# Stick-breaking attention: the causal mask moves from PE matmuls on the logits to GpSimd selects on the softplus terms and the weights

A Trainium2 kernel in raw Bass, reviewed for correctness before it was run.

## The reference

~~~python
import math
import jax, jax.numpy as jnp
from jax import lax
import numpy as np
D_MODEL = 2048
BATCH = 1
SEQ = 256
DEPTH = 1
CHUNK = 64
N_MIXERS = 2
EPS = 1e-6
GLA_HEADS = 4
GLA_KEY_WIDTH = D_MODEL // 2
GLA_VAL_WIDTH = D_MODEL
GLA_DK = GLA_KEY_WIDTH // GLA_HEADS
GLA_DV = GLA_VAL_WIDTH // GLA_HEADS
GLA_GATE_RANK = 16
GLA_GATE_TEMP = 16.0
GLA_IN_WIDTH = 2 * GLA_KEY_WIDTH + 2 * GLA_VAL_WIDTH + GLA_GATE_RANK
S5_WIDTH = D_MODEL // 2
S5_GROUP = 16
S5_GROUPS = S5_WIDTH // S5_GROUP
S5_STATE = 64
S5_DT_MIN = 1e-3
S5_DT_MAX = 1e-1
S5_EIG_CLIP = -1e-4
MLP_HIDDEN = 4 * D_MODEL
def _rmsnorm(x, g):
    xf = x.astype(jnp.float32)
    y = xf * lax.rsqrt(jnp.mean(xf * xf, axis=-1, keepdims=True) + EPS)
    return (y * g.astype(jnp.float32)).astype(x.dtype)
def _gla_mixer(h, w_in, w_gate_up, b_gate, o_norm, w_out):
    bsz, seq, _ = h.shape
    nc = seq // CHUNK
    proj = h @ w_in
    q, k, v, r, g_low = jnp.split(
        proj,
        [GLA_KEY_WIDTH, 2 * GLA_KEY_WIDTH, 2 * GLA_KEY_WIDTH + GLA_VAL_WIDTH,
         2 * GLA_KEY_WIDTH + 2 * GLA_VAL_WIDTH], axis=-1)
    log_a = jax.nn.log_sigmoid((g_low @ w_gate_up + b_gate).astype(jnp.float32)) / GLA_GATE_TEMP
    def to_chunks(t, dh):
        return t.reshape(bsz, nc, CHUNK, GLA_HEADS, dh).transpose(1, 0, 3, 2, 4).astype(jnp.float32)
    qc = to_chunks(q, GLA_DK) * (GLA_DK ** -0.5)
    kc = to_chunks(k, GLA_DK)
    vc = to_chunks(v, GLA_DV)
    ac = to_chunks(log_a, GLA_DK)
    cum = jnp.cumsum(ac, axis=3)
    total = cum[:, :, :, -1:, :]
    k_dec = kc * jnp.exp(total - cum)
    chunk_decay = jnp.exp(total[:, :, :, 0, :])
    def step(state, xs):
        q_c, k_c, v_c, d_c = xs
        state = d_c[..., None] * state + jnp.einsum('bhck,bhcv->bhkv', k_c, v_c)
        return state, jnp.einsum('bhck,bhkv->bhcv', q_c, state)
    s0 = jnp.zeros((bsz, GLA_HEADS, GLA_DK, GLA_DV), jnp.float32)
    _, o = lax.scan(step, s0, (qc, k_dec, vc, chunk_decay))
    o = o * lax.rsqrt(jnp.mean(o * o, axis=-1, keepdims=True) + EPS) * o_norm.astype(jnp.float32)
    o = o.transpose(1, 0, 3, 2, 4).reshape(bsz, seq, GLA_VAL_WIDTH).astype(h.dtype)
    return (o * jax.nn.silu(r)) @ w_out
def _s5_mixer(h, w_in, lam_re, lam_im, log_dt, b_re, b_im, c_re, c_im, d_skip, w_out):
    bsz, seq, _ = h.shape
    u = (h @ w_in).astype(jnp.float32)
    ug = u.reshape(bsz, seq, S5_GROUPS, S5_GROUP)
    lr = jnp.minimum(lam_re.astype(jnp.float32), S5_EIG_CLIP)
    li = lam_im.astype(jnp.float32)
    dt = jnp.exp(log_dt.astype(jnp.float32))[:, None]
    mag = jnp.exp(lr * dt)
    ang = li * dt
    ab_re = mag * jnp.cos(ang)
    ab_im = mag * jnp.sin(ang)
    den = lr * lr + li * li
    nr = ab_re - 1.0
    f_re = (nr * lr + ab_im * li) / den
    f_im = (ab_im * lr - nr * li) / den
    br = b_re.astype(jnp.float32)
    bi = b_im.astype(jnp.float32)
    bb_re = f_re[..., None] * br - f_im[..., None] * bi
    bb_im = f_re[..., None] * bi + f_im[..., None] * br
    bu_re = jnp.einsum('gnc,blgc->blgn', bb_re, ug)
    bu_im = jnp.einsum('gnc,blgc->blgn', bb_im, ug)
    a_re = jnp.broadcast_to(ab_re, bu_re.shape)
    a_im = jnp.broadcast_to(ab_im, bu_im.shape)
    def combine(e1, e2):
        a1r, a1i, b1r, b1i = e1
        a2r, a2i, b2r, b2i = e2
        return (a2r * a1r - a2i * a1i,
                a2r * a1i + a2i * a1r,
                a2r * b1r - a2i * b1i + b2r,
                a2r * b1i + a2i * b1r + b2i)
    _, _, x_re, x_im = lax.associative_scan(combine, (a_re, a_im, bu_re, bu_im), axis=1)
    y = (jnp.einsum('gcn,blgn->blgc', c_re.astype(jnp.float32), x_re)
         - jnp.einsum('gcn,blgn->blgc', c_im.astype(jnp.float32), x_im))
    y = y.reshape(bsz, seq, S5_WIDTH) + d_skip.astype(jnp.float32) * u
    y = jax.nn.gelu(y).astype(h.dtype)
    val, gate = jnp.split(y @ w_out, 2, axis=-1)
    return val * jax.nn.sigmoid(gate)
def _sq_relu_mlp(h, w_up, w_down):
    a = jax.nn.relu(h @ w_up)
    return (a * a) @ w_down
def first_inputs(seed: int = 0) -> dict:
    key = jax.random.key(seed)
    ks = jax.random.split(key, 24)
    n_gla = len(range(0, DEPTH, N_MIXERS))
    n_s5 = len(range(1, DEPTH, N_MIXERS))
    res_scale = (2 * DEPTH) ** -0.5
    def nrm(k, shape, scale):
        return jax.random.normal(k, shape, jnp.float32) * scale
    def gain(k, shape):
        return 1.0 + 0.02 * jax.random.normal(k, shape, jnp.float32)
    lam_im0 = math.pi * jnp.arange(S5_STATE, dtype=jnp.float32)
    return {
        'x': jax.random.normal(ks[0], (BATCH, SEQ, D_MODEL), jnp.float32),
        'gla_norm': gain(ks[1], (n_gla, D_MODEL)),
        'gla_w_in': nrm(ks[2], (n_gla, D_MODEL, GLA_IN_WIDTH), D_MODEL ** -0.5),
        'gla_w_gate_up': nrm(ks[3], (n_gla, GLA_GATE_RANK, GLA_KEY_WIDTH), GLA_GATE_RANK ** -0.5),
        'gla_b_gate': 1.0 + 0.1 * jax.random.normal(ks[4], (n_gla, GLA_KEY_WIDTH), jnp.float32),
        'gla_o_norm': gain(ks[5], (n_gla, GLA_DV)),
        'gla_w_out': nrm(ks[6], (n_gla, GLA_VAL_WIDTH, D_MODEL), GLA_VAL_WIDTH ** -0.5 * res_scale),
        's5_norm': gain(ks[7], (n_s5, D_MODEL)),
        's5_w_in': nrm(ks[8], (n_s5, D_MODEL, S5_WIDTH), D_MODEL ** -0.5),
        's5_lam_re': -0.5 + 0.01 * jax.random.normal(ks[9], (n_s5, S5_GROUPS, S5_STATE), jnp.float32),
        's5_lam_im': lam_im0 + 0.01 * jax.random.normal(ks[10], (n_s5, S5_GROUPS, S5_STATE), jnp.float32),
        's5_log_dt': jax.random.uniform(ks[11], (n_s5, S5_GROUPS), jnp.float32,
                                        minval=math.log(S5_DT_MIN), maxval=math.log(S5_DT_MAX)),
        's5_b_re': nrm(ks[12], (n_s5, S5_GROUPS, S5_STATE, S5_GROUP), (2 * S5_GROUP) ** -0.5),
        's5_b_im': nrm(ks[13], (n_s5, S5_GROUPS, S5_STATE, S5_GROUP), (2 * S5_GROUP) ** -0.5),
        's5_c_re': nrm(ks[14], (n_s5, S5_GROUPS, S5_GROUP, S5_STATE), (2 * S5_STATE) ** -0.5),
        's5_c_im': nrm(ks[15], (n_s5, S5_GROUPS, S5_GROUP, S5_STATE), (2 * S5_STATE) ** -0.5),
        's5_d': jax.random.normal(ks[16], (n_s5, S5_WIDTH), jnp.float32),
        's5_w_out': nrm(ks[17], (n_s5, S5_WIDTH, 2 * D_MODEL), S5_WIDTH ** -0.5 * res_scale),
        'mlp_norm': gain(ks[18], (DEPTH, D_MODEL)),
        'mlp_w_up': nrm(ks[19], (DEPTH, D_MODEL, MLP_HIDDEN), D_MODEL ** -0.5),
        'mlp_w_down': nrm(ks[20], (DEPTH, MLP_HIDDEN, D_MODEL), MLP_HIDDEN ** -0.5 * res_scale),
        'final_norm': gain(ks[21], (D_MODEL,)),
    }
def first_block(x, gla_norm, gla_w_in, gla_w_gate_up, gla_b_gate, gla_o_norm, gla_w_out,
              s5_norm, s5_w_in, s5_lam_re, s5_lam_im, s5_log_dt, s5_b_re, s5_b_im,
              s5_c_re, s5_c_im, s5_d, s5_w_out, mlp_norm, mlp_w_up, mlp_w_down, final_norm):
    h = x
    for i in range(DEPTH):
        j = i // N_MIXERS
        if i % N_MIXERS == 0:
            h = h + _gla_mixer(_rmsnorm(h, gla_norm[j]), gla_w_in[j], gla_w_gate_up[j],
                               gla_b_gate[j], gla_o_norm[j], gla_w_out[j])
        else:
            h = h + _s5_mixer(_rmsnorm(h, s5_norm[j]), s5_w_in[j], s5_lam_re[j], s5_lam_im[j],
                              s5_log_dt[j], s5_b_re[j], s5_b_im[j], s5_c_re[j], s5_c_im[j],
                              s5_d[j], s5_w_out[j])
        h = h + _sq_relu_mlp(_rmsnorm(h, mlp_norm[i]), mlp_w_up[i], mlp_w_down[i])
    return _rmsnorm(h, final_norm)
D_MIX = D_MODEL
SB_WIDTH = D_MIX // 2
LRU_WIDTH = D_MIX - SB_WIDTH
SB_HEAD_DIM = 128
SB_HEADS = SB_WIDTH // SB_HEAD_DIM
LRU_BLOCKS = 8
LRU_BLOCK_DIM = LRU_WIDTH // LRU_BLOCKS
CONV_WIDTH = 4
LRU_C = 8.0
Q_BLOCK = 128
D_IN = 4 * SB_WIDTH + 2 * LRU_WIDTH
def rmsnorm(x, gain):
    xf = x.astype(jnp.float32)
    y = xf * lax.rsqrt(jnp.mean(xf * xf, axis=-1, keepdims=True) + EPS)
    return (y * gain.astype(jnp.float32)).astype(x.dtype)
def stick_breaking_attention(q, k, v):
    B, H, S, Dh = q.shape
    n_blk = S // Q_BLOCK
    q_blocks = q.reshape(B, H, n_blk, Q_BLOCK, Dh).transpose(2, 0, 1, 3, 4)
    k_pos = jnp.arange(S, dtype=jnp.int32)
    scale = Dh ** -0.5
    def one_block(args):
        q_blk, blk = args
        z = jnp.einsum('bhqd,bhkd->bhqk', q_blk, k).astype(jnp.float32) * scale
        q_pos = blk * Q_BLOCK + jnp.arange(Q_BLOCK, dtype=jnp.int32)
        mask = k_pos[None, :] < q_pos[:, None]
        log_fail = jnp.where(mask, jax.nn.log_sigmoid(-z), 0.0)
        after = lax.cumsum(log_fail, axis=3, reverse=True) - log_fail
        log_w = jax.nn.log_sigmoid(z) + after
        w = jnp.where(mask, jnp.exp(log_w), 0.0)
        return jnp.einsum('bhqk,bhkd->bhqd', w.astype(v.dtype), v)
    out = lax.map(one_block, (q_blocks, jnp.arange(n_blk, dtype=jnp.int32)))
    return out.transpose(1, 2, 0, 3, 4).reshape(B, H, S, Dh)
def causal_depthwise_conv(x, w, b):
    S = x.shape[1]
    xp = jnp.pad(x, ((0, 0), (CONV_WIDTH - 1, 0), (0, 0)))
    out = xp[:, 0:S, :] * w[0]
    for i in range(1, CONV_WIDTH):
        out = out + xp[:, i:i + S, :] * w[i]
    return out + b
def rg_lru(x, w_a, b_a, w_x, b_x, lam):
    B, S, C = x.shape
    xb = x.reshape(B, S, LRU_BLOCKS, LRU_BLOCK_DIM)
    r = jax.nn.sigmoid(jnp.einsum('bsgi,gij->bsgj', xb, w_a).reshape(B, S, C) + b_a)
    i = jax.nn.sigmoid(jnp.einsum('bsgi,gij->bsgj', xb, w_x).reshape(B, S, C) + b_x)
    log_a = -LRU_C * r.astype(jnp.float32) * jax.nn.softplus(-lam.astype(jnp.float32))
    a = jnp.exp(log_a)
    u = jnp.sqrt(-jnp.expm1(2.0 * log_a)) * (i * x).astype(jnp.float32)
    def combine(left, right):
        a_l, b_l = left
        a_r, b_r = right
        return a_l * a_r, a_r * b_l + b_r
    _, h = lax.associative_scan(combine, (a, u), axis=1)
    return h.astype(x.dtype)
def second_inputs(seed: int = 0) -> dict:
    key = jax.random.key(seed)
    ks = jax.random.split(key, 14)
    L = DEPTH
    x = jax.random.normal(ks[0], (BATCH, SEQ, D_MODEL), jnp.float32)
    norm_gain = 1.0 + 0.02 * jax.random.normal(ks[1], (L, D_MODEL), jnp.float32)
    w_in = jax.random.normal(ks[2], (L, D_MODEL, D_IN), jnp.float32) * D_MODEL ** -0.5
    q_norm_gain = 1.0 + 0.02 * jax.random.normal(ks[3], (L, SB_HEAD_DIM), jnp.float32)
    k_norm_gain = 1.0 + 0.02 * jax.random.normal(ks[4], (L, SB_HEAD_DIM), jnp.float32)
    conv_w = jax.random.normal(ks[5], (L, CONV_WIDTH, LRU_WIDTH), jnp.float32) * CONV_WIDTH ** -0.5
    conv_b = 0.01 * jax.random.normal(ks[6], (L, LRU_WIDTH), jnp.float32)
    lru_w_a = jax.random.normal(ks[7], (L, LRU_BLOCKS, LRU_BLOCK_DIM, LRU_BLOCK_DIM), jnp.float32) * LRU_BLOCK_DIM ** -0.5
    lru_b_a = 0.01 * jax.random.normal(ks[8], (L, LRU_WIDTH), jnp.float32)
    lru_w_x = jax.random.normal(ks[9], (L, LRU_BLOCKS, LRU_BLOCK_DIM, LRU_BLOCK_DIM), jnp.float32) * LRU_BLOCK_DIM ** -0.5
    lru_b_x = 0.01 * jax.random.normal(ks[10], (L, LRU_WIDTH), jnp.float32)
    u = jax.random.uniform(ks[11], (L, LRU_WIDTH), jnp.float32, minval=0.9, maxval=0.999)
    s = u ** (1.0 / LRU_C)
    lru_lambda = jnp.log(s) - jnp.log1p(-s)
    w_out = jax.random.normal(ks[12], (L, D_MIX, D_MODEL), jnp.float32) * D_MIX ** -0.5
    return {"x": x, "norm_gain": norm_gain, "w_in": w_in, "q_norm_gain": q_norm_gain,
            "k_norm_gain": k_norm_gain, "conv_w": conv_w, "conv_b": conv_b,
            "lru_w_a": lru_w_a, "lru_b_a": lru_b_a, "lru_w_x": lru_w_x, "lru_b_x": lru_b_x,
            "lru_lambda": lru_lambda, "w_out": w_out}
def second_block(x, norm_gain, w_in, q_norm_gain, k_norm_gain, conv_w, conv_b,
              lru_w_a, lru_b_a, lru_w_x, lru_b_x, lru_lambda, w_out):
    B, S, _ = x.shape
    h = x
    for l in range(DEPTH):
        xn = rmsnorm(h, norm_gain[l])
        proj = jnp.einsum('bsd,de->bse', xn, w_in[l])
        q, k, v, g_sb, x_lru, g_lru = jnp.split(
            proj, np.cumsum([SB_WIDTH] * 4 + [LRU_WIDTH]).tolist(), axis=-1)
        def heads(t):
            return t.reshape(B, S, SB_HEADS, SB_HEAD_DIM)
        qh = rmsnorm(heads(q), q_norm_gain[l]).transpose(0, 2, 1, 3)
        kh = rmsnorm(heads(k), k_norm_gain[l]).transpose(0, 2, 1, 3)
        vh = heads(v).transpose(0, 2, 1, 3)
        y_sb = stick_breaking_attention(qh, kh, vh).transpose(0, 2, 1, 3).reshape(B, S, SB_WIDTH)
        y_sb = y_sb * jax.nn.silu(g_sb)
        xc = causal_depthwise_conv(x_lru, conv_w[l], conv_b[l])
        y_lru = rg_lru(xc, lru_w_a[l], lru_b_a[l], lru_w_x[l], lru_b_x[l], lru_lambda[l])
        y_lru = y_lru * jax.nn.silu(g_lru)
        y = jnp.concatenate([y_sb, y_lru], axis=-1)
        h = h + jnp.einsum('bse,ed->bsd', y, w_out[l])
    return h
def setup_inputs(seed=0):
    out = dict(first_inputs(seed))
    for name, value in second_inputs(seed + 1).items():
        if name != "x":
            out[name + "_2"] = value
    return out
def reference(
    x, gla_norm, gla_w_in, gla_w_gate_up, gla_b_gate, gla_o_norm, gla_w_out, s5_norm, s5_w_in,
    s5_lam_re, s5_lam_im, s5_log_dt, s5_b_re, s5_b_im, s5_c_re, s5_c_im, s5_d, s5_w_out,
    mlp_norm, mlp_w_up, mlp_w_down, final_norm, norm_gain_2, w_in_2, q_norm_gain_2,
    k_norm_gain_2, conv_w_2, conv_b_2, lru_w_a_2, lru_b_a_2, lru_w_x_2, lru_b_x_2, lru_lambda_2,
    w_out_2,
):
    x = first_block(
        x, gla_norm, gla_w_in, gla_w_gate_up, gla_b_gate, gla_o_norm, gla_w_out, s5_norm,
        s5_w_in, s5_lam_re, s5_lam_im, s5_log_dt, s5_b_re, s5_b_im, s5_c_re, s5_c_im, s5_d,
        s5_w_out, mlp_norm, mlp_w_up, mlp_w_down, final_norm,
    )
    return second_block(
        x, norm_gain_2, w_in_2, q_norm_gain_2, k_norm_gain_2, conv_w_2, conv_b_2, lru_w_a_2,
        lru_b_a_2, lru_w_x_2, lru_b_x_2, lru_lambda_2, w_out_2,
    )
_drawn_inputs = setup_inputs
def setup_inputs(seed=0):
    import zlib
    import numpy as np
    out = dict(_drawn_inputs(seed))
    spreads = {}
    factors = {'gla_norm': 3.004,
     'gla_o_norm': 6.191,
     'mlp_norm': 3.675,
     'norm_gain_2': 3.952,
     'q_norm_gain_2': 8.0,
     'k_norm_gain_2': 8.0,
     'conv_b_2': 4.145,
     'lru_b_a_2': 64.0,
     'lru_b_x_2': 40.338}
    for name, (base, spread) in spreads.items():
        noise = np.random.default_rng([zlib.crc32(name.encode()), seed]).standard_normal(out[name].shape)
        drawn = base * np.exp(spread * noise) if base else spread * noise
        out[name] = __import__('jax').numpy.asarray(drawn.astype(out[name].dtype))
    for name, factor in factors.items():
        out[name] = (out[name] * factor).astype(out[name].dtype)
    return out
~~~

## The kernel before

This version passed the check below.

Parts that the change does not touch are left out, as marked.

~~~python
import concourse.bass as bass
from concourse import mybir
from contextlib import ExitStack
F32 = mybir.dt.float32
F32R = mybir.dt.float32r
ALU = mybir.AluOpType
ACT = mybir.ActivationFunctionType
AX = mybir.AxisListType
P = 128
D = 2048
S = 256
TT = S // P
KT = D // P
N = 512
CK = 2
CH = KT // CK
RING = 4
EPS = 1e-6
CHUNK = 64
GH = 4
GDK = 256
RANK = 16
LOW = 32 + RANK
HD = 128
SH = 8
LRU_C = 8.0
CONV = 4
MLP_BLOCKS = 4
KINDS = "kkqq" + "vr" * GH + "oooo" + ("uuuu" + "dddd") * (MLP_BLOCKS - 1) + "uuuuDDDD" \
    + "xxKKQQVVggll" + "ffff"
PANELS = len(KINDS)
FIRST_O = KINDS.index("o")
FIRST_U = KINDS.index("u")
FIRST_DL = KINDS.index("D")
FIRST_X = KINDS.index("x")
FIRST_F = KINDS.index("f")
ST_X, ST_O, ST_MLP, ST_FIN, ST_N2, ST_KQ, ST_ALL = 0, 1, 5, 6, 7, 8, 12
ST_WIDTH = [TT] * ST_KQ + [TT * 4] * (ST_ALL - ST_KQ)
CONV_TAPS = ({5: (3, 2), 6: (1, 0)}, {5: (3,), 6: (2,), 12: (1,), 13: (0,)})
# ... lines 40 to 56 left out
def lru_step(t, c, j):
    return CH * (t - FIRST_X - 2 - j) + c - 8 * j
def gated_block_kernel(nc, weights, x, x_turned, columns, w_gate_low, w_gate_up, gla_b_gate, gla_o_norm,
                       final_norm, q_norm_gain_2, k_norm_gain_2, lru_w_a_2, lru_w_x_2, out):
    ctx = ExitStack()
    with ctx:
        def sb(name, shape, dt=F32):
            return ctx.enter_context(nc.sbuf_tensor(name, shape, dt))
        def sem(name):
            return ctx.enter_context(nc.semaphore(name))
        raw = sb("raw", [P, RING, CK, N])
        w_hi = sb("w_hi", [P, RING, CK, N], F32R)
        w_lo = sb("w_lo", [P, RING, CK, N], F32R)
        xa = sb("xa", [P, KT, 2, S], F32R)
        xb = sb("xb", [P, KT, 2, S], F32R)
        xa_hi, xa_lo = xa[:, :, 0, :], xa[:, :, 1, :]
        xb_hi, xb_lo = xb[:, :, 0, :], xb[:, :, 1, :]
        h = sb("h", [P, TT, D])
        stage = sb("stage", [P, 2, TT, N])
        ident = sb("ident", [P, P])
        suffix = sb("suffix", [P, P], F32R)
        ident_r = sb("ident_r", [P, P], F32R)
        below = sb("below", [P, P], F32R)
        neg_ones = sb("neg_ones", [P, P], F32R)
        neg_mask = sb("neg_mask", [P, P], F32R)
        neg_half = sb("neg_half", [P, 8])
        par = sb("par", [P, P])
        qk_gain = sb("qk_gain", [P, 4])
        o_gain = sb("o_gain", [P, N])
        sums = sb("sums", [P, 80])
        ms = sb("ms", [P, ST_ALL, 8])
        rs = sb("rs", [P, ST_ALL, 8])
        scl = sb("scl", [P, 20])
        lru_par = sb("lru_par", [P, 40])
        ARENA = 16384
        arena_at = (nc.sbuf_usable_end - 4 * ARENA) // 64 * 64
        arena = nc.alloc_sbuf_tensor_at("arena", [P, ARENA], F32, offset=arena_at)
        gate_w = nc.alloc_sbuf_tensor_at("gate_w", [P, KT, LOW], F32R,
                                         offset=arena_at + 4 * (ARENA - KT * LOW))
        assert nc.sbuf_base <= arena_at
        def room(start, *dims):
            size = 1
            for n in dims:
                size *= n
            v = arena[:, start:start + size]
            if len(dims) == 2:
# ... lines 103 to 130 left out
        junk_o = room(12900, N)
        draft = room(13500, 3, P)
        fin_gain = room(8192, D)
        junk_h = room(10240, N)
# ... lines 135 to 140 left out
        PAD = CONV - 1
# ... lines 142 to 147 left out
        y_t = room(8192, 8, S)
        soft = room(10240, 2, 384)
        soft_sp = room(11008, 2, 384)
        sp_hi = nc.alloc_sbuf_tensor_at("sp_hi", [P, 2, 384], F32R, offset=arena_at + 4 * 15616)
        sp_lo = nc.alloc_sbuf_tensor_at("sp_lo", [P, 2, 384], F32R, offset=arena_at + 4 * 14592)
        wts = room(11776, 2, 384)
        zt2 = room(12544, TT, N)
        prod = room(13568, 2, N)
        sq2 = room(14592, TT, N)
        banks = ctx.enter_context(nc.psum_tensor("banks", [P, 8, N], F32))
        tp, aux = banks[:, 4:6, :], banks[:, 6:8, :]
        def acc(t, tt):
            return banks[:, first_bank(t) + tt, :]
# ... lines 161 to 186 left out
        la_rounded, la_split = sem("la_rounded"), sem("la_split")
        span_ready, decay_ready = sem("span_ready"), sem("decay_ready")
        suf_ready, suf_out = sem("suf_ready"), sem("suf_out")
        keys_act, keys_ready = sem("keys_act"), sem("keys_ready")
        r1_ready = sem("r1_ready")
        sq_q, sc_ready, sc_act, sc_dve = sem("sq_q"), sem("sc_ready"), sem("sc_act"), sem("sc_dve")
        vals_act, vals_dve = sem("vals_act"), sem("vals_dve")
        o_ready, o_read = sem("o_ready"), sem("o_read")
        silu_act = sem("silu_act")
        h_added = sem("h_added")
        h_squared = sem("h_squared")
        relu_dve = sem("relu_dve")
        late_in = sem("late_in")
        r2_ready = sem("r2_ready")
        lam_act, lam_ready = sem("lam_act"), sem("lam_ready")
        conv_ready = sem("conv_ready")
        lru_mm, lru_th = sem("lru_mm"), sem("lru_th")
        lru_exp, lru_sq, lru_root, lru_done = sem("lru_exp"), sem("lru_sq"), sem("lru_root"), sem("lru_done")
        kq_sq, kq_red = sem("kq_sq"), sem("kq_red")
        v2_act, v2_dve = sem("v2_act"), sem("v2_dve")
        z_ready, ln_out, sp_out = sem("z_ready"), sem("ln_out"), sem("sp_out")
        lw_ready, w_out_s, y_ready, y_out = sem("lw_ready"), sem("w_out_s"), sem("y_ready"), sem("y_out")
        prod_out = sem("prod_out")
        out_ready, half_done = sem("out_ready"), sem("half_done")
        out_sent = [sem(f"out_sent{i}") for i in range(2)]
        def stage_z(b):
            return stage[:, b, :, :].rearrange("p t (a s) -> p (t a) s", s=S)
        def stage_u(b, g):
            return stage_z(b)[:, 2 * g:2 * g + 2, :]
        def woven_first(w, n, k):
            return w[:, n, k, :].rearrange("p (a b) -> p b a", a=2)
        def woven(w, slot, k):
            return w[:, slot, :, k * S:(k + 1) * S].rearrange("p a b -> p b a")
        def unwoven(m):
            return m.rearrange("p j (b a) -> p j a b", a=TT)
        def by_tile(m):
            return m.rearrange("p j (a b) -> p j a b", a=TT)
        def turns(m):
            return m.rearrange("p (a b) -> p b a", a=2)
        def pairs(m):
            return m.rearrange("p (b a) -> p b a", a=2)
        SCORED = ((slice(0, 64), slice(0, S), slice(0, S)), (slice(0, 64), slice(S, S + P), slice(S + P, 2 * S)),
                  (slice(64, 128), slice(64, S), slice(64, S)),
# ... lines 230 to 235 left out
        Q_X, Q_O, Q_M, Q_F, Q_N, Q_KQ = 0, 2, 10, 18, 26, 40
        L_SP, L_NEG, L_BA, L_BX, L_T = 0, 8, 16, 24, 32
# ... lines 238 to 272 left out
        def _(pool):
            steps = [0]
            def link(ins):
                steps[0] += 1
                ins.then_inc(pool_chain, 1)
                pool.wait_ge(pool_chain, steps[0])
            def triangle(m, value, op, base=0):
                link(pool.memset(m, value))
                link(pool.affine_select(out=m, in_=m, compare_op=op, fill=0.0, base=base,
                                        pattern=[[-1, P]], channel_multiplier=1))
            link(pool.memset(ident[:, :], 0.0))
            link(pool.affine_select(out=ident[:, :], in_=ident[:, :], compare_op=ALU.not_equal,
                                    fill=1.0, base=0, pattern=[[-1, P]], channel_multiplier=1))
            pool.memset(neg_half[:, :], -0.5).then_inc(consts, 1)
            link(pool.memset(gate_w[:, :, :].bitcast(F32), 0.0))
            link(pool.memset(g_low[:, :].bitcast(F32), 0.0))
            pool.memset(spans[:, :, :].bitcast(F32), 0.0).then_inc(consts, 1)
            triangle(draft[:, 2, :], 1.0 / 16, ALU.is_gt)
            link(pool.affine_select(out=draft[:, 2, 0:CHUNK], in_=draft[:, 2, 0:CHUNK],
                                    compare_op=ALU.is_ge, fill=0.0, base=CHUNK - 1,
                                    pattern=[[0, CHUNK]], channel_multiplier=-1))
            for t, p0, a, b in ((0, 64, 0, 1), (1, 64, 2, 3), (1, 0, 5, 7), (1, 64, 6, 7)):
                link(pool.memset(spans[p0:p0 + 64, t, a:b].bitcast(F32), 1.0 / 16))
            triangle(draft[:, 0, :], -1.0, ALU.is_ge)
            triangle(draft[:, 1, :], -2.0 ** 100, ALU.is_ge)
            pool.tensor_copy(suffix[:, :], draft[:, 2, :])
            pool.tensor_copy(ident_r[:, :], ident[:, :])
            pool.tensor_copy(below[:, :], draft[:, 0, :])
            pool.tensor_copy(neg_mask[:, :], draft[:, 1, :])
            pool.memset(neg_ones[:, :].bitcast(F32), -1.0).then_inc(consts, 1)
            pool.wait_ge(chunk_used, 3)
            pool.dma_start(w_up_gate, w_gate_up).then_inc(up_in, 16)
            pool.wait_ge(chunk_used, CH - 2)
            pool.dma_start(b_gate, gla_b_gate[0].partition_broadcast(P)).then_inc(bias_in, 16)
            pool.wait_ge(chunk_used, CH)
            pool.dma_start(qk_gain[:, 0:1], q_norm_gain_2[0].rearrange("(p a) -> p a", a=1)).then_inc(gain_in, 16)
            pool.dma_start(qk_gain[:, 1:2], k_norm_gain_2[0].rearrange("(p a) -> p a", a=1)).then_inc(gain_in, 16)
            pool.dma_start(o_gain[:, :], gla_o_norm[0].partition_broadcast(P)).then_inc(gain_in, 16)
            def power(i):
                pool.wait_ge(ms_ready, i + 1)
                w = ST_WIDTH[i]
                pool.tensor_tensor(rs[:, i, 0:w], ms[:, i, 0:w], neg_half[:, 0:w], ALU.pow)\
                    .then_inc(rs_ready, 1)
            pool.wait_ge(consts, 3)
            for i in range(ST_MLP):
                power(i)
            pool.wait_ge(chunk_used, CH * (FIRST_O + 1))
            pool.wait_ge(tp_lo, groups_before(FIRST_O + 1))
            pool.dma_start(fin_gain, final_norm.partition_broadcast(P)).then_inc(late_in, 16)
            pool.dma_start(lru_w[:, 0, :, :], lru_w_a_2[0].rearrange("g i j -> i g j")).then_inc(late_in, 16)
            pool.dma_start(lru_w[:, 1, :, :], lru_w_x_2[0].rearrange("g i j -> i g j")).then_inc(late_in, 16)
            for i in range(ST_MLP, ST_ALL):
                power(i)
        @block.tensor
        def _(pe):
            def operand(kind):
                return (xa_hi, xa_lo) if kind in "kqvruxKQVgl" else (xb_hi, xb_lo)
            def multiply(t, c):
                if c == 0:
                    if t == FIRST_U:
                        pe.wait_ge(o_read, GH)
                        pe.wait_ge(tp_lo, groups_before(t))
                    if t >= 2:
                        for s, kinds in ((acc_read_act, "kqvruxKQVgl"), (acc_read_dve, "kqvouDdxKQVf")):
                            pe.wait_ge(s, count(kinds, t - 2))
                first = KINDS[t] != KINDS[t - 1] and KINDS[t] in "oudDxf" or t == 0
                if first:
                    if t == 0:
                        pe.wait_ge(tp_lo, c + 1)
                    else:
                        src = {"o": FIRST_O - 8 + 1 + 2 * (c // 2), "u": FIRST_U - 4 + c // 2}
                        pe.wait_ge(tp_lo, groups_before(src.get(KINDS[t], t - 4 + c // 2) + 1) + c % 2 + 1)
                pe.wait_ge(lo_ready, CH * t + c + 1)
                if KINDS[t] == "u":
                    multiply_up(t, c).then_inc(chunk_used, 1)
# ... lines 348 to 352 left out
            def multiply_tile(t, c, k, tt):
# ... lines 354 to 356 left out
                xs = slice(tt * P, (tt + 1) * P)
                pe.matmul(o, xh[:, kt, xs], woven(w_hi, slot, k), start=kt == 0, stop=False)
                pe.matmul(o, xh[:, kt, xs], woven(w_lo, slot, k), start=False, stop=False)
                ends = t == PANELS - 1 and tt == 1 and kt == CK * (CH - 2) - 1
                return pe.matmul(o, xl[:, kt, xs], woven(w_hi, slot, k), start=False, stop=kt == KT - 1 or ends)
            def multiply_last():
                t, first = PANELS - 1, CH - 2
# ... lines 364 to 368 left out
                for half, o in ((0, acc(t, 1)[:, 0:S]), (1, tp[:, 0, 0:S])):
                    for c in range(first, CH):
                        slot = (CH * t + c) % RING
                        for k in range(CK):
                            kt = CK * c + k
                            own = slice(k * S + half * P, k * S + (half + 1) * P)
                            for xs, w in ((xb_hi, w_hi), (xb_hi, w_lo), (xb_lo, w_hi)):
                                begins = half == 1 and kt == CK * first and xs is xb_hi and w is w_hi
                                last = pe.matmul(o, xs[:, kt, P:S], w[:, slot, :, own].rearrange("p a b -> p b a"),
                                                 start=begins, stop=kt == KT - 1 and xs is xb_lo,
                                                 skip_group_check=half == 0)
                        if half == 1:
                            last.then_inc(chunk_used, 1)
# ... lines 382 to 393 left out
            def multiply_first(c):
                for k, x_rounded, rounded, x_rest, rest in ((0, x0_hi, first_hi, x0_lo, first_lo),
# ... lines 396 to 399 left out
                    for xs, ws, ready in ((xa_hi, w_hi, rounded),
# ... lines 401 to 403 left out
                        for tt in range(TT):
                            last = pe.matmul(acc(0, tt), xs[:, kt, tt * P:(tt + 1) * P], woven_first(ws, c, k),
                                             start=kt == 0 and ws is w_hi and xs is xa_hi, stop=False)
                last.then_inc(chunk_used, 1)
            def multiply_next(c):
                pe.wait_ge(tp_hi, c + 1)
                pe.wait_ge(hi_ready, c + 1)
                for xs, ws in ((xa_hi, w_hi), (xa_lo, w_hi), (xa_hi, w_lo)):
# ... lines 412 to 415 left out
                    for k in range(CK):
                        kt = CK * c + k
                        for tt in range(TT):
                            last = pe.matmul(acc(0, tt), xs[:, kt, tt * P:(tt + 1) * P], woven(ws, c, k),
                                             start=False, stop=False)
                last.then_inc(chunk_used, 1)
            def group(bank, it_wait, src, swapped=0):
# ... lines 423 to 425 left out
                for k in range(2):
                    for tt in range(TT):
                        at = 2 * k + (tt ^ swapped)
                        last = pe.transpose(banks[:, bank, at * P:(at + 1) * P], src(k, tt), ident[:, :])
                last.then_inc(tp_ready, 1)
            def turn_panel(t):
# ... lines 432 to 447 left out
            def gate_low():
                pe.wait_ge(wg_lo, 1)
                pe.wait_ge(tp_lo, CH)
                for kt in range(KT):
                    for i, xs in enumerate((xa_hi, xa_lo)):
                        last = pe.matmul(aux[0:LOW, 0, 0:S], gate_w[:, kt, :],
                                         xs[:, kt, :].rearrange("p (a b) -> p b a", a=TT),
                                         start=kt == 0 and i == 0, stop=kt == KT - 1 and i == 1)
                last.then_inc(low_ready, 1)
            def gate_up(i):
# ... lines 458 to 461 left out
                own, cols = slice(tt * P, (tt + 1) * P), slice(half * N, (half + 1) * N)
                pe.matmul(banks[:, gate_bank(i), :], g_low[:, own], turns(up_hi[:, cols]), start=True, stop=False)
                pe.matmul(banks[:, gate_bank(i), :], g_low[:, own], turns(up_lo[:, cols]), start=False, stop=True)\
                    .then_inc(gate_ready, 1)
            def span_sums():
                pe.wait_ge(gate_out, 4)
                pe.wait_ge(la_split, 2)
                for k in range(8):
                    for i, (part, tt) in enumerate(((la_hi, 0), (la_lo, 0), (la_hi, 1), (la_lo, 1))):
                        last = pe.matmul(aux[:, k // 4, k % 4 * P:(k % 4 + 1) * P], part[:, tt, k * P:(k + 1) * P],
                                         spans[:, tt, :], start=i == 0, stop=i == 3)
                last.then_inc(span_ready, 1)
# ... lines 474 to 486 left out
            def gla_scores(hd):
                pe.wait_ge(sq_q, hd + 1)
                pe.wait_ge(tp_hi, groups_before(3))
                if hd >= 2:
                    pe.wait_ge(sc_act, hd - 1)
                    pe.wait_ge(sc_dve, hd - 1)
                b = aux[:, hd % 2, :].rearrange("p (s t) -> p s t", s=TT)
                for k in range(2):
                    kk = 2 * hd + k
# ... lines 496 to 508 left out
            def gla_out(hd):
# ... lines 510 to 516 left out
                for i, tt, st in ((0, 0, 0), (1, 1, 0), (2, 1, 1)):
                    own = slice(i * P, (i + 1) * P)
                    for p, (s, v) in enumerate(((scores_hi, vals_hi), (scores_hi, vals_lo), (scores_lo, vals_hi))):
                        last = pe.matmul(aux[:, tt, :], s[:, hd, own], turns(v[:, st, :]), start=p == 0 and st == 0,
                                         stop=p == 2 and st == tt)
                last.then_inc(o_ready, 1)
            def lru_gates(b):
                pe.wait_ge(conv_ready, b // 4 + 1)
                if b >= 2:
                    pe.wait_ge(lru_th, b - 1)
                else:
                    pe.wait_ge(late_in, 48)
                for i in range(2):
                    last = pe.matmul(aux[:, b % 2, i * S:(i + 1) * S], lru_w[:, i, b, :],
                                     conv[:, b % 4, :], start=i == 0, stop=True, skip_group_check=True)
                last.then_inc(lru_mm, 1)
            def sb_logits(h0):
                pair = (h0, h0 + 1)
                if h0 == 0:
                    pe.wait_ge(tp_hi, groups_before(55))
                    pe.wait_ge(tp_lo, groups_before(55))
                else:
                    pe.wait_ge(y_out, h0)
                for hd in pair:
                    b = aux[:, hd % 2, :]
                    pe.matmul(b[:, 0:S], k2_t[:, hd, 0:P], q2_t[:, hd, :], start=True, stop=False,
                              skip_group_check=True)
                    pe.matmul(b[:, S:S + P], k2_t[:, hd, P:S], q2_t[:, hd, 0:P], start=False, stop=False,
                              skip_group_check=True)
                for hd in pair:
                    pe.matmul(aux[:, hd % 2, P:S + P], ident_r[:, :],
                              neg_mask[:, :].unsqueeze(1).to_broadcast([P, 2, P]), start=False, stop=False,
                              skip_group_check=True).then_inc(z_ready, 1)
            def sb_breaks(h0):
                pair = (h0, h0 + 1)
                for hd in pair:
                    pe.wait_ge(sp_out, hd + 1)
                    for part in (sp_hi, sp_lo):
                        pe.matmul(aux[:, hd % 2, 0:384], below[:, :], part[:, hd % 2, :], start=False, stop=False,
                                  skip_group_check=True)
                for hd in pair:
                    for part in (sp_hi, sp_lo):
                        last = pe.matmul(aux[:, hd % 2, 0:P], neg_ones[:, :], part[:, hd % 2, S:S + P], start=False,
                                         stop=part is sp_lo, skip_group_check=True)
                    last.then_inc(lw_ready, 1)
            def sb_values(h0):
                for hd in (h0, h0 + 1):
                    pe.wait_ge(w_out_s, hd + 1)
                    pe.wait_ge(v2_act, hd // 4 + 1)
                    pe.wait_ge(v2_dve, hd // 4 + 1)
                    b = aux[:, hd % 2, :]
                    w = wts[:, hd % 2, :]
                    v = slice(hd * P, (hd + 1) * P)
                    pe.matmul(b[:, 0:S], v2[:, 0, v], w[:, 0:S], start=True, stop=False, skip_group_check=True)
                    pe.matmul(b[:, 0:P], v2[:, 1, v], w[:, S:S + P], start=False, stop=True,
                              skip_group_check=True).then_inc(y_ready, 1)
            def after(t, c):
                prev = KINDS[t - 1] if t else ""
                late = 6 if prev in "KQ" else 3 if prev == "D" or prev == "r" and t < FIRST_O else 2
                if t >= 1 and prev in "qrogDxlKQ" and c == late:
                    turn_panel(t)
                if t == 0:
                    if c == 6:
                        gate_low()
                    if c == 7:
                        for i in range(4):
                            gate_up(i)
                if t == 2:
                    if c == 3:
# ... lines 586 to 601 left out
                if 55 <= t <= 58:
                    h0 = 2 * (t - 55)
                    if c == 0:
                        sb_logits(h0)
                    if c == 3:
                        sb_breaks(h0)
                    if c == 5:
                        sb_values(h0)
            def run(t):
                for c in range(CH):
# ... lines 612 to 622 left out
            def keep_running(n):
                for _ in range(n):
                    pe.transpose(aux[:, 0, 0:P], ident[:, :], ident[:, :])
            pe.wait_ge(pool_chain, 2)
            keep_running(16)
# ... lines 628 to 632 left out
        def _(act):
# ... lines 634 to 673 left out
            def before(t, c):
# ... lines 675 to 764 left out
                if prev and prev in "qroDx" and c == (4 if prev == "D" or prev == "r" and t < FIRST_O else 3):
                    for g in range(2):
                        G = groups_before(t) + g + 1
# ... lines 768 to 826 left out
                if t == 2:
                    if c == 4:
                        act.wait_ge(span_ready, 1)
                        act.activation(decay, aux.rearrange("p b (k n) -> p (b k) n", n=P)[:, :, 0:7], ACT.Exp)\
                            .then_inc(decay_ready, 1)
                    if c == 5:
# ... lines 833 to 839 left out
                if (t, c) in ((3, 6), (4, 1), (4, 6), (5, 1)):
                    hd = ((3, 6), (4, 1), (4, 6), (5, 1)).index((t, c))
                    act.wait_ge(sc_ready, hd + 1)
                    for rows, to, src in SCORED:
                        ins = act.activation(scores_hi[rows, hd, to], aux[rows, hd % 2, src], ACT.Copy)
                    ins.then_inc(sc_act, 1)
                if prev == "v" and c == 3:
# ... lines 847 to 881 left out
                if 55 <= t <= 58:
# ... lines 883 to 891 left out
                    if c == 4:
                        for hd in (2 * (t - 55), 2 * (t - 55) + 1):
                            act.wait_ge(lw_ready, hd + 1)
                            act.activation(wts[:, hd % 2, :], aux[:, hd % 2, 0:384], ACT.Exp)\
                                .then_inc(w_out_s, 1)
            def run(t):
                for c in range(CH):
# ... lines 899 to 929 left out
        def _(dve):
# ... lines 931 to 998 left out
            def before(t, c):
# ... lines 1000 to 1002 left out
                if c == 0 and t:
# ... lines 1004 to 1039 left out
                    if prev and prev in "odD":
# ... lines 1041 to 1048 left out
                        if prev == "o":
                            dve.tensor_tensor(hj, hj, acc_both(q), ALU.add).then_inc(h_added, 1)
                        else:
                            for tt in range(TT):
# ... lines 1053 to 1081 left out
                    if prev and prev in "gl":
                        dve.wait_ge(silu_act, count("rgl", q))
                        dve.scalar_tensor_tensor(out=stage[:, b, :, :], in0=stage[:, b, :, :], scalar=1.0,
                                                 in1=zt2, op0=ALU.add, op1=ALU.mult).then_inc(stage_dve, 1)
                    if prev == "f":
                        j = q - FIRST_F
# ... lines 1088 to 1094 left out
                        for tt, cols in ((0, whole), (1, whole)) if t < PANELS else ((0, whole), (1, left), (1, right)):
                            if t == PANELS and cols is left:
                                dve.wait_ge(half_done, 2)
                            ins = dve.scalar_tensor_tensor(
                                out=stage[:, b, tt, cols], in0=h[:, tt, j * N:(j + 1) * N][:, cols],
                                scalar=rs[:, ST_FIN, tt:tt + 1], in1=acc(q, tt)[:, cols],
                                op0=ALU.mult, op1=ALU.add)
                            if t == PANELS and cols is right:
                                link(ins)
                                panel_done(dve, t)
                                ins = dve.tensor_tensor(stage[:, b, tt, cols], stage[:, b, tt, cols], tp[:, 0, 0:S],
                                                        ALU.add)
                            ins.then_inc(out_ready, 1)
                        if t < PANELS:
                            dve.wait_ge(out_ready, TT * (j + 1))
                            dve.sem_inc(acc_read_dve, 1)
                if prev == "D" and c == 1:
# ... lines 1112 to 1115 left out
                    dve.tensor_tensor(h[:, :, j * N:(j + 1) * N], h[:, :, j * N:(j + 1) * N],
                                      fin_gain[:, j * N:(j + 1) * N].unsqueeze(1).to_broadcast([P, TT, N]),
                                      ALU.mult).then_inc(stage_dve, 1)
                if prev == "u" and c == 2:
# ... lines 1120 to 1124 left out
                if prev and prev in "qroDx" and c == (4 if prev == "D" or prev == "r" and t < FIRST_O else 3):
                    for g in range(2):
                        G = groups_before(t) + g + 1
# ... lines 1128 to 1164 left out
                if t == FIRST_U and c == 2:
                    dve.wait_ge(sq_ready, 18)
                    link(dve.tensor_reduce(scl[:, T0:T0 + 2],
                                           sums[:, Q_M:Q_M + 8].rearrange("p (t j) -> p t j", j=4),
                                           AX.X, ALU.add))
                    mean(ST_MLP, scl[:, T0:T0 + 2], D)
                if t == FIRST_U + 1 and c == 3:
# ... lines 1172 to 1174 left out
                if t == FIRST_X and c == 4:
                    dve.wait_ge(sq_ready, 34)
                    link(dve.tensor_reduce(scl[:, T0:T0 + 2],
                                           sums[:, Q_F:Q_F + 8].rearrange("p (t j) -> p t j", j=4),
                                           AX.X, ALU.add))
                    mean(ST_FIN, scl[:, T0:T0 + 2], D)
                    link(dve.tensor_reduce(scl[:, T1:T1 + 2],
                                           sums[:, Q_N:Q_N + 8].rearrange("p (t j) -> p t j", j=4),
                                           AX.X, ALU.add))
                if t == FIRST_X and c == 6:
                    dve.wait_ge(rs_ready, ST_FIN + 1)
# ... lines 1186 to 1196 left out
                if t == 0:
# ... lines 1198 to 1203 left out
                    if c == 6:
                        dve.wait_ge(low_ready, 1)
                        low = aux[0:LOW, 0, 0:S].rearrange("p (b a) -> p a b", a=TT)
                        rounded = g_low[0:LOW, :].rearrange("p (a b) -> p a b", a=TT)
                        link(dve.tensor_copy(rounded, low))
# ... lines 1209 to 1222 left out
                if t == 1:
                    if c == 6:
                        split_log(0)
                    if c in (1, 2):
                        for i in (2 * c - 2, 2 * c - 1):
# ... lines 1228 to 1231 left out
                            dve.scalar_tensor_tensor(
                                out=z_gate[:, i, :], in0=banks[:, gate_bank(i), :],
                                scalar=rs[:, ST_X, tt:tt + 1], in1=b_gate[:, half * N:(half + 1) * N],
                                op0=ALU.mult, op1=ALU.add).then_inc(gate_out, 1)
                    if c in (4, 6):
                        tt = (c - 4) // 2
# ... lines 1238 to 1244 left out
                if t == 2:
                    if c == 1:
                        dve.wait_ge(lam_act, 1)
                        lam = par[:, C_LAM:C_LAM + 8]
                        link(dve.tensor_scalar(lru_par[:, L_SP:L_SP + 8], lam, -1.0, 0.0, ALU.mult, ALU.max))
                        link(dve.tensor_tensor(lru_par[:, L_SP:L_SP + 8], lru_par[:, L_SP:L_SP + 8],
                                               lru_par[:, L_T:L_T + 8], ALU.add))
                        link(dve.tensor_scalar(lru_par[:, L_SP:L_SP + 8], lru_par[:, L_SP:L_SP + 8],
                                               LRU_C / 2, None, ALU.mult))
# ... lines 1254 to 1277 left out
                if (t, c) in ((3, 7), (4, 2), (4, 7), (5, 1)):
                    hd = ((3, 7), (4, 2), (4, 7), (5, 1)).index((t, c))
                    dve.wait_ge(sc_act, hd + 1)
                    for rows, to, src in SCORED:
                        ins = dve.tensor_tensor(scores_lo[rows, hd, to], aux[rows, hd % 2, src],
                                                scores_hi[rows, hd, to].bitcast(F32), ALU.subtract)
                    ins.then_inc(sc_dve, 1)
# ... lines 1285 to 1288 left out
                for j in range(2):
# ... lines 1290 to 1295 left out
                    for w in taps:
                        for i in range(4):
                            col = C_CONV + 8 * w + 4 * j + i
                            wcol = par[:, col:col + 1]
                            if w == 3:
                                ins = dve.tensor_scalar(
                                    conv[:, i, :], lru_x[:, i, w:w + S], wcol,
                                    par[:, C_CB + 4 * j + i:C_CB + 4 * j + i + 1], ALU.mult, ALU.add)
                            else:
                                ins = dve.scalar_tensor_tensor(
                                    out=conv[:, i, :], in0=lru_x[:, i, w:w + S], scalar=wcol,
                                    in1=conv[:, i, :], op0=ALU.mult, op1=ALU.add)
                        if w:
                            link(ins)
                        else:
                            ins.then_inc(conv_ready, 1)
                for j in range(2):
                    step = lru_step(t, c, j)
                    if step == 3:
                        dve.wait_ge(lru_th, 4 * j + 4)
                        link(dve.scalar_tensor_tensor(out=th_i, in0=th_i, scalar=1.0, in1=conv,
                                                      op0=ALU.add, op1=ALU.mult))
                    if step == 4:
                        dve.wait_ge(lru_exp, j + 1)
                        link(dve.tensor_tensor(th_r, lru_a, lru_a, ALU.mult))
                        dve.scalar_tensor_tensor(out=lru_u, in0=th_r, scalar=1.0, in1=lru_u,
                                                 op0=ALU.add, op1=ALU.mult).then_inc(lru_sq, 1)
                    if step == 7:
                        dve.wait_ge(lru_root, j + 1)
                        link(dve.tensor_tensor(th_i, lru_u, th_i, ALU.mult))
                        for i in range(4):
                            ins = dve.tensor_tensor_scan(lru_h[:, 4 * j + i, :], lru_a[:, i, :],
                                                         th_i[:, i, :], 0.0, ALU.mult, ALU.add)
                        ins.then_inc(lru_done, 1)
                if prev and prev in "KQ":
                    i = q - 50
                    if c == 2:
                        dve.wait_ge(kq_red, i + 1)
                        s8 = sums[:, Q_KQ + 8 * i:Q_KQ + 8 * i + 8]
                        link(dve.tensor_reduce(s8.rearrange("p (t n) -> p t n", n=4),
                                               sq2.rearrange("p t (n d) -> p t n d", d=HD), AX.X, ALU.add))
                        mean(ST_KQ + i, s8, HD)
                    if c == 3:
                        dve.wait_ge(rs_ready, ST_KQ + i + 1)
                        st = stage[:, b, :, :].rearrange("p t (n d) -> p (t n) d", d=HD)
                        dve.tensor_tensor(st, st, rs[:, ST_KQ + i, :].unsqueeze(2).to_broadcast([P, 8, HD]),
                                          ALU.mult).then_inc(stage_dve, 1)
                if 55 <= t <= 58:
                    if c in (1, 2):
                        hd = 2 * (t - 55) + c - 1
                        dve.wait_ge(ln_out, hd + 1)
                        i = hd % 2
                        link(dve.scalar_tensor_tensor(out=soft_sp[:, i, :], in0=aux[:, i, 0:384],
                                                      scalar=0.0, in1=soft[:, i, :], op0=ALU.max,
                                                      op1=ALU.add))
                        link(dve.tensor_copy(sp_hi[:, i, :], soft_sp[:, i, :]))
                        dve.tensor_tensor(sp_lo[:, i, :], soft_sp[:, i, :], sp_hi[:, i, :].bitcast(F32),
                                          ALU.subtract).then_inc(sp_out, 1)
                    if c == 6:
                        for hd in (2 * (t - 55), 2 * (t - 55) + 1):
                            dve.wait_ge(y_ready, hd + 1)
                            dve.tensor_copy(y_t[:, hd, P:S], aux[:, hd % 2, 0:P])
                            dve.tensor_copy(y_t[:, hd, 0:P], aux[:, hd % 2, P:S]).then_inc(y_out, 1)
            def run(t):
                for c in range(CH):
                    before(t, c)
                    if t < PANELS:
                        split_lo(t, c)
            def rest_weights(n, k, done):
                dve.tensor_tensor(w_lo[:, n, k, :], raw[:, n, k, :], w_hi[:, n, k, :].bitcast(F32), ALU.subtract)\
                    .then_inc(done, 1)
            def rest_x0(k, done):
                dve.scalar_tensor_tensor(
                    out=xa_lo[:, k, :], in0=x_t[:, k, :], scalar=par[:, C_GLA + k:C_GLA + k + 1],
                    in1=xa_hi[:, k, :].bitcast(F32), op0=ALU.mult, op1=ALU.subtract).then_inc(done, 1)
            dve.wait_ge(first_hi, 1)
# ... lines 1372 to 1392 left out
_OUT = (1, S, D)
# ... lines 1394 to 1427 left out
def kernel(**inputs):
    import numpy as np
    import concourse.bacc as bacc
    from concourse.bass_utils import run_bass_kernel_spmd as run
    nc = bacc.Bacc("TRN2", target_bir_lowering=False, num_devices=1)
    arrays, args = {}, []
    laid = lay_out({name: np.asarray(a) for name, a in inputs.items()})
    for name, a in laid.items():
        a = np.ascontiguousarray(a)
        arrays[f"in_{name}"] = a
        args.append(nc.dram_tensor(f"in_{name}", a.shape, F32, kind="ExternalInput").ap())
    out = nc.dram_tensor("result", _OUT, F32, kind="ExternalOutput").ap()
# ... lines 1440 to 1442 left out
~~~

## The change

The change takes the causal mask of the stick-breaking attention off the tensor engine. Adding -2^100 to the two diagonal logit blocks through `ident_r` and `neg_mask` is dropped. GpSimd instead zeroes the masked entries in place, first in `soft_sp` before its hi/lo split and then in `wts` before the value matmul. Three semaphores, `sp_sum`, `sp_kept` and `w_kept`, put the otherwise idle GpSimd into the chain, and two constant tiles with their set-up are saved.

~~~diff
--- before.py
+++ after.py
@@ -74,12 +74,10 @@
         h = sb("h", [P, TT, D])
         stage = sb("stage", [P, 2, TT, N])
         ident = sb("ident", [P, P])
         suffix = sb("suffix", [P, P], F32R)
-        ident_r = sb("ident_r", [P, P], F32R)
         below = sb("below", [P, P], F32R)
         neg_ones = sb("neg_ones", [P, P], F32R)
-        neg_mask = sb("neg_mask", [P, P], F32R)
         neg_half = sb("neg_half", [P, 8])
         par = sb("par", [P, P])
         qk_gain = sb("qk_gain", [P, 4])
         o_gain = sb("o_gain", [P, N])
@@ -204,8 +202,9 @@
         lru_exp, lru_sq, lru_root, lru_done = sem("lru_exp"), sem("lru_sq"), sem("lru_root"), sem("lru_done")
         kq_sq, kq_red = sem("kq_sq"), sem("kq_red")
         v2_act, v2_dve = sem("v2_act"), sem("v2_dve")
         z_ready, ln_out, sp_out = sem("z_ready"), sem("ln_out"), sem("sp_out")
+        sp_sum, sp_kept, w_kept = sem("sp_sum"), sem("sp_kept"), sem("w_kept")
         lw_ready, w_out_s, y_ready, y_out = sem("lw_ready"), sem("w_out_s"), sem("y_ready"), sem("y_out")
         prod_out = sem("prod_out")
         out_ready, half_done = sem("out_ready"), sem("half_done")
         out_sent = [sem(f"out_sent{i}") for i in range(2)]
@@ -293,13 +292,10 @@
                                     pattern=[[0, CHUNK]], channel_multiplier=-1))
             for t, p0, a, b in ((0, 64, 0, 1), (1, 64, 2, 3), (1, 0, 5, 7), (1, 64, 6, 7)):
                 link(pool.memset(spans[p0:p0 + 64, t, a:b].bitcast(F32), 1.0 / 16))
             triangle(draft[:, 0, :], -1.0, ALU.is_ge)
-            triangle(draft[:, 1, :], -2.0 ** 100, ALU.is_ge)
             pool.tensor_copy(suffix[:, :], draft[:, 2, :])
-            pool.tensor_copy(ident_r[:, :], ident[:, :])
             pool.tensor_copy(below[:, :], draft[:, 0, :])
-            pool.tensor_copy(neg_mask[:, :], draft[:, 1, :])
             pool.memset(neg_ones[:, :].bitcast(F32), -1.0).then_inc(consts, 1)
             pool.wait_ge(chunk_used, 3)
             pool.dma_start(w_up_gate, w_gate_up).then_inc(up_in, 16)
             pool.wait_ge(chunk_used, CH - 2)
@@ -322,8 +318,19 @@
             pool.dma_start(lru_w[:, 0, :, :], lru_w_a_2[0].rearrange("g i j -> i g j")).then_inc(late_in, 16)
             pool.dma_start(lru_w[:, 1, :, :], lru_w_x_2[0].rearrange("g i j -> i g j")).then_inc(late_in, 16)
             for i in range(ST_MLP, ST_ALL):
                 power(i)
+            def keep_earlier(m):
+                m = m[:, P:384].rearrange("p (n t) -> p n t", t=P)
+                return pool.affine_select(out=m, in_=m, compare_op=ALU.is_gt, fill=0.0, base=0,
+                                          pattern=[[0, 2], [1, P]], channel_multiplier=-1)
+            for h0 in range(0, SH, 2):
+                for hd in (h0, h0 + 1):
+                    pool.wait_ge(sp_sum, hd + 1)
+                    keep_earlier(soft_sp[:, hd % 2, :]).then_inc(sp_kept, 1)
+                for hd in (h0, h0 + 1):
+                    pool.wait_ge(w_out_s, hd + 1)
+                    keep_earlier(wts[:, hd % 2, :]).then_inc(w_kept, 1)
         @block.tensor
         def _(pe):
             def operand(kind):
                 return (xa_hi, xa_lo) if kind in "kqvruxKQVgl" else (xb_hi, xb_lo)
@@ -541,12 +548,8 @@
                     b = aux[:, hd % 2, :]
                     pe.matmul(b[:, 0:S], k2_t[:, hd, 0:P], q2_t[:, hd, :], start=True, stop=False,
                               skip_group_check=True)
                     pe.matmul(b[:, S:S + P], k2_t[:, hd, P:S], q2_t[:, hd, 0:P], start=False, stop=False,
-                              skip_group_check=True)
-                for hd in pair:
-                    pe.matmul(aux[:, hd % 2, P:S + P], ident_r[:, :],
-                              neg_mask[:, :].unsqueeze(1).to_broadcast([P, 2, P]), start=False, stop=False,
                               skip_group_check=True).then_inc(z_ready, 1)
             def sb_breaks(h0):
                 pair = (h0, h0 + 1)
                 for hd in pair:
@@ -560,9 +563,9 @@
                                          stop=part is sp_lo, skip_group_check=True)
                     last.then_inc(lw_ready, 1)
             def sb_values(h0):
                 for hd in (h0, h0 + 1):
-                    pe.wait_ge(w_out_s, hd + 1)
+                    pe.wait_ge(w_kept, hd + 1)
                     pe.wait_ge(v2_act, hd // 4 + 1)
                     pe.wait_ge(v2_dve, hd // 4 + 1)
                     b = aux[:, hd % 2, :]
                     w = wts[:, hd % 2, :]
@@ -1344,11 +1347,12 @@
                     if c in (1, 2):
                         hd = 2 * (t - 55) + c - 1
                         dve.wait_ge(ln_out, hd + 1)
                         i = hd % 2
-                        link(dve.scalar_tensor_tensor(out=soft_sp[:, i, :], in0=aux[:, i, 0:384],
-                                                      scalar=0.0, in1=soft[:, i, :], op0=ALU.max,
-                                                      op1=ALU.add))
+                        dve.scalar_tensor_tensor(out=soft_sp[:, i, :], in0=aux[:, i, 0:384], scalar=0.0,
+                                                 in1=soft[:, i, :], op0=ALU.max, op1=ALU.add)\
+                            .then_inc(sp_sum, 1)
+                        dve.wait_ge(sp_kept, hd + 1)
                         link(dve.tensor_copy(sp_hi[:, i, :], soft_sp[:, i, :]))
                         dve.tensor_tensor(sp_lo[:, i, :], soft_sp[:, i, :], sp_hi[:, i, :].bitcast(F32),
                                           ALU.subtract).then_inc(sp_out, 1)
                     if c == 6:
~~~

## The check

The check is the build for the chip, then a run in the instruction-level simulator with its race detector on. The run must end, and the outputs must be finite and agree with the reference within bounds. The ways it can end:

A. it passes
B. a data race: two accesses to the same memory (SBUF, PSUM or DRAM) that nothing orders, a PSUM bank conflict among them
C. a semaphore race: a wait that different increments can meet, or an increment or clear that is not ordered with a wait and can change what the wait sees
D. deadlock or hang: instructions wait on each other for ever, whether the build finds the cycle, the simulator stops, or the run times out
E. NaN or inf turns up in an output or on the way
F. wrong values: finite, but they differ from the reference by more than the check allows
G. a read of memory that was never written or still holds another tile's data, or an access out of bounds
H. the build refuses the kernel: no space, an operand or instruction that the hardware rules do not allow, or a check of the builder such as low-precision accumulation
I. the chip stops the program with an error

## The review, before the run

**Mask geometry.** The old `triangle(draft[:, 1, :], -2.0 ** 100, ALU.is_ge)` kept -2^100 where p - j >= 0, that is key >= query. The new select keeps where j - p > 0 and fills 0 elsewhere, which is the exact complement. Columns `P:384` are the two diagonal blocks, and `[[0, 2], [1, P]]` restarts j in each block. Safe.

**soft_sp.** DVE writes it and increments `sp_sum`. Pool waits `hd + 1`, selects and increments `sp_kept`. DVE waits `hd + 1` before `tensor_copy(sp_hi...)`. That wait also replaces the dropped `link`. Each semaphore has one producer and eight increments against waits of 1 to 8. The next write of the same half, two heads later, follows `sp_kept`. Safe.

**wts.** ACT writes and increments `w_out_s`, Pool selects, and PE waits `w_kept`. ACT rewrites the half only after `lw_ready` of the next pair. PE issues that after its own `w_kept` wait and after `y_out`. The value matmul that overwrites the bank is still behind the Exp read, through Pool. Safe.

**z_ready.** It is still one increment per head, now on the second logits matmul. The group was already read while open with `stop=False`. The banks per head are unchanged.

**Pool order and deadlock.** `power(11)` needs the last K/Q statistic, made at t = 54, and the selects start at t = 55. Within a pair Pool serves two `sp_sum`, then two `w_out_s`. DVE produces at c = 1 and 2, PE breaks at c = 3, ACT takes the exponential at c = 4 and PE multiplies at c = 5. No cycle.

**Constants.** `consts` still reaches 3. `pe.wait_ge(pool_chain, 2)` concerns only the first two links. `draft[:, 1, :]` is no longer read in the shown code. A leftover use of `ident_r` in an omitted line would break the build, but none is visible.

**Numerics, softplus side.** A masked entry used to give softplus(-2^100) = 0 and is now filled with 0. The sums from `below` and `neg_ones` are therefore the same.

**Numerics, exponential side.** This is the place that deserves the least trust. The Exp reads all of `aux[:, hd % 2, 0:384]` and runs before the select.

For an allowed entry the argument is z minus the sum of softplus over keys >= m. That sum includes the entry's own softplus, so the argument is at most about 0.

For a masked entry every later key in that block's column is masked too. Its whole sum is 0, so the argument is the bare z. Formerly -2^100 sat there and the result was 0.

The inputs make z large. `q_norm_gain_2` and `k_norm_gain_2` are both multiplied by 8. With normalised vectors of length sqrt(128), the dot product has a spread near sqrt(128). The scale 128^-0.5 cancels that, so z has a spread of about 64.

fp32 exp overflows above 88.7, which is only 1.39 spreads. About 8% of masked entries exceed it. Each diagonal block has 128·129/2 = 8256 masked entries, or 16512 per head, so roughly 1300 infs per head are likely. The Trainium skill's page "ScalarE: Activation LUTs" also says that `exp` overflows far positive. Nothing in `act.activation(wts[:, hd % 2, :], ..., ACT.Exp)` caps the argument.

The first infs land in `wts` at t = 55, c = 4. The later `keep_earlier(wts...)` replaces them with 0, so the output itself would be finite and right if intermediate infs were tolerated. A simulator that checks the finiteness of written values stops at the Exp. The earlier design kept this intermediate finite.

The remaining doubt is whether such a check covers intermediates. If it does not, the values match the previous version.

Chances: A 0.23, B 0.03, C 0.01, D 0.02, E 0.64, F 0.03, G 0.01, H 0.02, I 0.01.

Forecast: E.

## The result

The version produced NaN or inf.

~~~text
NonfiniteError: dt.float32@banks_set+3072:[[4096, 128], [1, 384]]_acted has 1488 nonfinite elements, 3.02734375%
~~~

## The repair

A later version passed the same check. Against the failing version:

~~~diff
--- before.py
+++ after.py
@@ -889,19 +889,21 @@
                         hd = 2 * (t - 55) + c - 1
                         act.wait_ge(z_ready, hd + 1)
                         e = soft[:, hd % 2, :]
                         link(act.activation(e, aux[:, hd % 2, 0:384], ACT.Abs))
                         link(act.activation(e, e, ACT.Exp, scale=-1.0))
                         act.activation(e, e, ACT.Ln, bias=1.0).then_inc(ln_out, 1)
                     if c == 4:
                         for hd in (2 * (t - 55), 2 * (t - 55) + 1):
                             act.wait_ge(lw_ready, hd + 1)
-                            act.activation(wts[:, hd % 2, :], aux[:, hd % 2, 0:384], ACT.Exp)\
+                            w = wts[:, hd % 2, :]
+                            link(act.activation(w, aux[:, hd % 2, 0:384], ACT.Abs))
+                            act.activation(w, w, ACT.Exp, scale=-1.0)\
                                 .then_inc(w_out_s, 1)
             def run(t):
                 for c in range(CH):
                     before(t, c)
                     if t < PANELS:
                         split_hi(t, c)
             act.dma_start(x_t[:, 0, :], x_turned[:, 0, :]).then_inc(x0_in, 16)
             act.dma_start(x_t[:, 1, :], x_turned[:, 1, :]).then_inc(xt_in[0], 16)
             act.wait_ge(pool_chain, 2)
~~~

## Why

**The fault.** The old `sb_logits` added `neg_mask`, -2^100, to the two diagonal blocks, columns `P:384` of `aux[:, hd % 2, :]`. The change removes that matmul. From then on nothing marks a masked logit in PSUM.

The new Pool select on `soft_sp` zeroes the masked softplus terms before `sp_hi` and `sp_lo` are made. For a masked entry, every later key in its column is masked too, so the `below` matmul adds 0 and the bank holds the bare z.

The unchanged line `act.activation(wts[:, hd % 2, :], aux[:, hd % 2, 0:384], ACT.Exp)` then takes exp(z). The second select, `keep_earlier(wts[:, hd % 2, :])`, runs only after `w_out_s`, which is after the Exp.

**The arithmetic.** Both gains carry a factor of 8, so z spreads over about 64. fp32 exp overflows above about 88.7, which is 1.39 spreads, a tail of about 8%. Masked entries per head are 2 · 128·129/2 = 16512, so about 1370 overflows are expected.

The message reports 1488 nonfinite elements out of 128 · 384 = 49152, which is its 3.02734375%. That is 9.0% of 16512, close to the estimate.

**The place.** The pattern starts at element 3072 = 6 · 512, with a partition step of 4096 = 8 · 512 and 384 columns. That is bank 6, `aux[:, 0, 0:384]`, an even head. The suffix `acted` fits the result of an activation on that operand. The Abs in the softplus chain also reads it, but cannot overflow at these sizes. The first Exp of this kind in code order belongs to head 0 at `t` = 55, `c` = 4; the message itself names no head.

**The repair.** It replaces the single Exp by `link(act.activation(w, aux[:, hd % 2, 0:384], ACT.Abs))` and `act.activation(w, w, ACT.Exp, scale=-1.0)`. Every argument is now -|x|, at most 0, so every result is at most about 1.

For an allowed entry x is z minus a sum that includes its own softplus(z), so x is at most 0 apart from rounding and exp(-|x|) equals exp(x). A slightly positive rounded x becomes slightly negative, which is negligible.

For a masked entry the value is finite but meaningless, and the Pool select still has to replace it with 0. So the overflow itself is cured, and no check is merely silenced.

`link` orders the in-place Exp after the Abs. `w_out_s` still follows the last PSUM read, because the Exp follows the Abs. The line `w = wts[:, hd % 2, :]` only gives the tile a short name. The softplus chain above it is unchanged context.

**Not settled.** The message does not say whether the values were inf or NaN; inf follows from the arithmetic. It also does not show what the output would have been had the run gone on. The code suggests correct values, not run.

## On a chip

Nothing shown says that a chip objects to an inf in `wts`; the Trainium skill's page "ScalarE: Activation LUTs" says that `exp` overflows far positive, that out-of-range inputs are clamped and that an input of +Inf gives +Inf, and it names no fault for these cases. If the select on GpSimd truly substitutes 0 for whatever it finds, an inf in a masked entry would not reach the output; this rests on the code and was not run on a chip.

## The review in hindsight

The review forecast E and named the right instruction. The step that decided it was to follow a masked entry, not only an allowed one, through the sums: "Its whole sum is 0, so the argument is the bare z." It then put the inputs' factors of 8 into numbers, which gave a spread of 64 against a limit of 88.7 and "roughly 1300 infs per head". The tool counted 1488 in one head's tile.

The doubt it left open was whether intermediates are checked for finiteness. The message settles that, since it names a PSUM operand marked `acted` and not an output. No real flaw appears in the argument.

## What to carry to other kernels

When a mask moves from before an exponential to after it, work out the argument of every entry that the mask will later discard. In this kernel those entries lost the mask's -2^100, and the sums that bound the kept ones add 0 to them. Put the real input scales into the range estimate, because here gains of 8 on both sides made about one masked entry in eleven overflow in the tile that the message reports. The check rejects a nonfinite result of an activation even when a later instruction would overwrite it, so bound the argument before the Exp, and check that the bound leaves the kept entries' values unchanged: -|x| does so here because their x is at most about 0.
